# A change to a kernel

A Trainium2 kernel in raw Bass. Each change is traced through the code before it is run; then its result is given, and at the end why.

## The inputs

From the reference program:

~~~python
D_MODEL = 1024
BATCH = 1
SEQ = 512
DEPTH = 1
DEC_BATCH = 8
DEC_SEQ = 8
PAST_LEN = 4096
PAGE_SIZE = 128
HEAD_DIM = 64
N_HEADS_DIFF = 4
DIFF_V_DIM = 2 * HEAD_DIM
N_HEADS_DIL = 8
DIL_PAIRS = ((128, 1), (512, 4), (2048, 16))
WINDOW_MAX = 2048
Q_BLOCK = 128
D_FF = -(-8 * D_MODEL // (3 * 256)) * 256
ROPE_THETA = 10000.0
NORM_EPS = 1e-6
SUBLN_EPS = 1e-5
Q_A_COLS = N_HEADS_DIFF * 2 * HEAD_DIM
V_A_COLS = N_HEADS_DIFF * DIFF_V_DIM
QKV_B_COLS = N_HEADS_DIL * HEAD_DIM
QKV_COLS = 2 * Q_A_COLS + V_A_COLS + 3 * QKV_B_COLS
MIX_WIDTH = V_A_COLS + QKV_B_COLS
SPLIT_POINTS = (Q_A_COLS, 2 * Q_A_COLS, 2 * Q_A_COLS + V_A_COLS,
                2 * Q_A_COLS + V_A_COLS + QKV_B_COLS, 2 * Q_A_COLS + V_A_COLS + 2 * QKV_B_COLS)
SCALE = HEAD_DIM ** -0.5
kernel_name = "hymba_diff_dilated_decode_step"
_drawn_inputs = setup_inputs
def setup_inputs(seed: int = 0) -> dict:
    key = jax.random.key(seed)
    ks = jax.random.split(key, 24)
    f32 = jnp.float32
    n_pages = PAST_LEN // PAGE_SIZE
    n_pool = (5 * DEC_BATCH * n_pages + 3) // 4
    w_buf = min(WINDOW_MAX, PAST_LEN)
    def nrm(k, shape, scale=1.0):
        return scale * jax.random.normal(k, shape, f32)
    page_table = jax.random.permutation(ks[4], n_pool)[:DEC_BATCH * n_pages].reshape(DEC_BATCH, n_pages).astype(jnp.int32)
    return {
        "x_prompt": nrm(ks[0], (BATCH, SEQ, D_MODEL)),
        "x_sample": nrm(ks[1], (DEC_BATCH, DEC_SEQ, D_MODEL)),
        "cache_k_diff": nrm(ks[2], (DEPTH, n_pool, PAGE_SIZE, N_HEADS_DIFF, 2 * HEAD_DIM)),
        "cache_v_diff": nrm(ks[3], (DEPTH, n_pool, PAGE_SIZE, N_HEADS_DIFF, DIFF_V_DIM)),
        "page_table": page_table,
        "state_k_win": nrm(ks[5], (DEPTH, DEC_BATCH, w_buf, N_HEADS_DIL, HEAD_DIM)),
        "state_v_win": nrm(ks[6], (DEPTH, DEC_BATCH, w_buf, N_HEADS_DIL, HEAD_DIM)),
        "norm_attn_g": 1.0 + nrm(ks[7], (DEPTH, D_MODEL), 0.01),
        "w_in": nrm(ks[8], (DEPTH, D_MODEL, QKV_COLS), D_MODEL ** -0.5),
        "lambda_q1": nrm(ks[9], (DEPTH, HEAD_DIM), 0.1),
        "lambda_k1": nrm(ks[10], (DEPTH, HEAD_DIM), 0.1),
        "lambda_q2": nrm(ks[11], (DEPTH, HEAD_DIM), 0.1),
        "lambda_k2": nrm(ks[12], (DEPTH, HEAD_DIM), 0.1),
        "subln_g": 1.0 + nrm(ks[13], (DEPTH, DIFF_V_DIM), 0.01),
        "w_out": nrm(ks[14], (DEPTH, MIX_WIDTH, D_MODEL), MIX_WIDTH ** -0.5),
        "norm_ffn_g": 1.0 + nrm(ks[15], (DEPTH, D_MODEL), 0.01),
        "w_gate": nrm(ks[16], (DEPTH, D_MODEL, D_FF), D_MODEL ** -0.5),
        "w_up": nrm(ks[17], (DEPTH, D_MODEL, D_FF), D_MODEL ** -0.5),
        "w_down": nrm(ks[18], (DEPTH, D_FF, D_MODEL), D_FF ** -0.5),
        "norm_final_g": 1.0 + nrm(ks[19], (D_MODEL,), 0.01),
    }
def setup_inputs(seed=0):
    import zlib
    import numpy as np
    out = dict(_drawn_inputs(seed))
    spreads = {}
    factors = {'norm_attn_g': 5.638,
     'lambda_q1': 6.487,
     'lambda_k1': 8.0,
     'subln_g': 38.311,
     'norm_ffn_g': 32.178,
     'norm_final_g': 31.997,
     'lambda_q2': 8.0,
     'lambda_k2': 8.0}
    for name, (base, spread) in spreads.items():
        noise = np.random.default_rng([zlib.crc32(name.encode()), seed]).standard_normal(out[name].shape)
        drawn = base * np.exp(spread * noise) if base else spread * noise
        out[name] = __import__('jax').numpy.asarray(drawn.astype(out[name].dtype))
    for name, factor in factors.items():
        out[name] = (out[name] * factor).astype(out[name].dtype)
    return out
~~~

## The kernel

This version passes the check below. Parts that the changes do not touch are left out, as marked.

~~~python
import math
import numpy as np
import concourse.bass as bass
from concourse import mybir
F32 = mybir.dt.float32
F32R = mybir.dt.float32r
I32 = mybir.dt.int32
ALU = mybir.AluOpType
ACT = mybir.ActivationFunctionType
AX = mybir.AxisListType
ds = bass.ds
P = 128
D = 1024
KT = D // P
SEQ, DB, DT = 512, 8, 8
NS = DB * DT
NT = SEQ + NS
HALF = NT // 2
NBLK = 5
ROWS = [P, P, P, P, NS]
PAST, PAGE, NPAGES, NPOOL = 4096, 128, 32, 320
WBUF, QKVB = 2048, 512
FF = 2816
FT = FF // P
SCALE = 64 ** -0.5
LAMBDA_INIT = 0.8 - 0.6 * math.exp(-0.3 * 0)
EPS, SUB_EPS = 1e-6, 1e-5
NEG = -1e30
CW = 1408
DOWN_K = FT // 2
DIL = ((128, 1), (512, 4), (2048, 16))
C_COS, C_SIN = 0, NT
C_WMASK = 2 * NT
C_DMASK = C_WMASK + SEQ
C_ID = C_DMASK + SEQ
C_LW = C_ID + P
WPAGES = 10
C_MINI = C_LW + WPAGES * P
C_SECOND = C_MINI + 2 * DT
C_END = C_SECOND + 1
def log_count(delta):
    delta = np.asarray(delta)
    n = sum(((delta >= 0) & (delta <= w) & (delta % d == 0)).astype(np.int64) for w, d in DIL)
    return np.where(n > 0, np.log(np.maximum(n, 1)) / SCALE, NEG).astype(np.float32)
# ... lines 45 to 88 left out
    def landed(self, slots, b, g):
        per_seq = sum(n for n, q in zip(self.dmas, slots) if q == slots[g])
        so_far = sum(n for n, q in zip(self.dmas[:g + 1], slots) if q == slots[g])
        return b * (16 * per_seq) + 16 * so_far
    def pt_slot(self, q):
        return q % 2
    def before(self, slots, b, g):
        same = [q for q in range(g) if slots[q] == slots[g]]
        if same:
            return b, same[-1]
        return b - 1, max(q for q in range(self.groups) if slots[q] == slots[g])
def build(nc, ins, outs):
    from contextlib import ExitStack
    ctx = ExitStack()
    with ctx:
        cursor = [(nc.sbuf_base + 63) // 64 * 64]
        def region(nbytes):
            at = cursor[0]
            cursor[0] += nbytes
            return at
        def at(name, shape, offset, dt=F32):
            return nc.alloc_sbuf_tensor_at(name, shape, dt, offset=offset)
# ... lines 111 to 122 left out
        h_lo = at("h_lo", [P, KT, NT], h0 + KT * NT * 4, F32R)
        a0 = region(2 * FT * NT * 4)
        a_hi = at("a_hi", [P, FT, NT], a0, F32R)
        a_lo = at("a_lo", [P, FT, NT], a0 + FT * NT * 4, F32R)
        f0 = region(4 * NT * 4)
        ffn_tmp = at("ffn_tmp", [P, 4, NT], f0)
# ... lines 129 to 193 left out
        def psum(name, banks):
            return ctx.enter_context(nc.psum_tensor(name, [P, banks, 512], F32))
        main_ps = psum("main_ps", 4)
        tr_ps = psum("tr_ps", 2)
        o_ps = psum("o_ps", 2)
        def sem(name):
            return ctx.enter_context(nc.semaphore(name))
# ... lines 201 to 204 left out
        w_hi_done, w_lo_done, w_used = sem("w_hi_done"), sem("w_lo_done"), sem("w_used")
# ... lines 206 to 228 left out
        e_copied, e_t, e_added = sem("e_copied"), sem("e_t"), sem("e_added")
        sig_done, gate_done, act_done, ahi_done, alo_done = (
            sem("sig_done"), sem("gate_done"), sem("act_done"), sem("ahi_done"), sem("alo_done"))
        y_scaled, y_out = sem("y_scaled"), sem("y_out")
        w_in = ins["w_in"].rearrange("l (k p) c -> p (l k) c", p=P)
# ... lines 234 to 245 left out
        C_OUT, C_GU, C_DOWN, C_ALL = 24, 32, 32 + 2 * FT, 32 + 2 * FT + 16
        N_CONST = 11
        N_STORE = 2 * (2 + 1 + DB)
        UNITS = KT * SEQ // P
        waits_met = sem("waits_met")
        def norm_bank(blk, q):
            return (tr_ps[:, q], main_ps[:, q], main_ps[:, 2 + q])[blk % 3]
        def settle(engine):
            engine.sem_inc(waits_met, 1)
        def load(sp, kd, b, g, keys, first, ids):
# ... lines 256 to 258 left out
            sb, q = kd.before(slots, b, g)
            if not kd.window and g % 2 == 0:
                ids[:] = nc.values_load_multi_w_load_instructions(
                    page_ids[0:1, ds(b * NPAGES + 4 * g, 8)], engines=[sp.engine], min_val=0, max_val=NPOOL - 1,
                    skip_runtime_bounds_check_because="page_table holds numbers of pages in the pool")[1]
            if not (first and g == slot):
                if keys:
                    sp.wait_ge(kd.kt_done, (sb * kd.groups + (q + 1)) * 4)
                else:
                    sp.wait_ge(kd.pv_items, sb * kd.items + (q + 1))
                settle(sp)
            if not kd.window:
                for k in range(4):
                    sp.dma_start(ring[:, slot, k, :], cache[ds(ids[4 * (g % 2) + k], 1)].squeeze(0)).then_inc(landed[slot], 16)
# ... lines 273 to 279 left out
        def load_mini(sp, kd, b, par, keys):
            buf, landed = (k_mini, kd.kmini_landed) if keys else (v_mini, kd.vmini_landed)
            if kd.window:
                src = (kw_s if keys else vw_s)[ds(b, 1), WBUF - DT:WBUF, :].squeeze(0)
            else:
                src = (kd_s if keys else vd_s)[ds(b, 1), :, :].squeeze(0)
            sp.dma_start(buf[0:DT, par, :], src).then_inc(landed[par], 16)
        def sequences(engine, step, between):
            def in_order(kd, first):
                for b in range(first, 2):
                    for g in range(kd.items):
                        step(kd, b, b, g)
                with engine.Fori(1, DB // 2) as i:
                    for j in range(2):
                        for g in range(kd.items):
                            step(kd, i * 2 + j, j, g)
# ... lines 296 to 307 left out
        def has_keys(b):
            return not isinstance(b, int) or b < DB
        def lagged(kd, b, par, g, lag):
            back, item = (1, g - lag) if g >= lag else (2, g - lag + kd.items)
            if isinstance(b, int) and not 0 <= b - back < DB:
                return None
            return b - back, (par + back) % 2, item
        block = ctx.enter_context(nc.Block())
        @block.sync
        def _(sp):
            consts = ins["consts"]
            def chunk(n, j, dst_cols, src, first=False):
                if not first:
                    sp.wait_ge(w_lo_done, n - 1)
                sp.dma_start(w_raw[:, j, 0:dst_cols[0] * P].rearrange("p (k c) -> p k c", c=P), src)\
                    .then_inc(w_landed[j], 16)
            PIECES = 4
            rows = (WBUF - DT) // PIECES
            def shift_window(name, b, q):
                src = ins["state_" + name].rearrange("l b r h d -> (l b) r (h d)")
                dst = outs[name + "_sample"].rearrange("l b r h d -> (l b) r (h d)")
                sp.dma_start(dst[ds(b, 1), q * rows:(q + 1) * rows, :], src[ds(b, 1), DT + q * rows:DT + (q + 1) * rows, :])\
                    .then_inc(copy_done, 16)
            LATE = 4
# ... lines 332 to 341 left out
            def w_in_chunk(n):
                kind, s, t = n // 8, n % 8 // 4, n % 4
                chunk(n, n % 2, (KT,), view[:, :, s, kind, t * P:(t + 1) * P], first=n < 2)
# ... lines 345 to 361 left out
            def store(dst, src):
                sp.dma_start(dst, src).then_inc(new_kv_out, 16)
            def store_new(tok, names, n_evac):
                sp.wait_ge(tok_evac, n_evac)
                for s, (prompt, sample) in enumerate(names):
                    c = slice(512 * s, 512 * s + 512)
                    store(outs[prompt].rearrange("l o (b p) h d -> p (l o b) (h d)", p=P), tok[:, 0:4, c])
                    if s == 0:
                        store(outs[sample].rearrange("l b t h d -> (l b t) (h d)"), tok[0:NS, 4, c])
                    else:
                        dst = outs[sample].rearrange("l b t h d -> (l b) t (h d)")
                        for b in range(DB):
                            store(dst[b, WBUF - DT:WBUF, :], tok[b * DT:(b + 1) * DT, 4, c])
# ... lines 375 to 416 left out
            def gate_up_chunks(t, shifts=None):
                for j, w in enumerate((w_gate, w_up)):
                    chunk(C_GU + t * 2 + j, j, (KT,), w[:, :, ds(t * P, P)])
                    if shifts:
                        shift_window("v_win", shifts[0], shifts[1] + j)
            with sp.Fori(0, LATE) as i:
                for half in range(2):
                    gate_up_chunks(i * 2 + half, (i + (DB - LATE), 2 * half))
            with sp.Fori(2 * LATE, FT) as t:
                gate_up_chunks(t)
            with sp.Fori(0, KT) as m:
                chunk(C_DOWN + m * 2, 0, (DOWN_K,), w_down[:, 0:DOWN_K, ds(m * P, P)])
                chunk(C_DOWN + m * 2 + 1, 1, (DOWN_K,), w_down[:, DOWN_K:FT, ds(m * P, P)])
            yp = outs["y_prompt"].rearrange("o (b p) d -> p (o b) d", p=P)
            ys = outs["y_sample"].rearrange("b t d -> (b t) d")
# ... lines 432 to 438 left out
        def _(pool):
            nc.gpsimd.memset(ones[:, :], 1.0).then_inc(ones_set, 1)
            def split(n, j, width):
                pool.wait_ge(w_hi_done, n + 1)
                nc.gpsimd.tensor_tensor(w_lo[:, j, 0:width], w_raw[:, j, 0:width],
                                        w_hi[:, j, 0:width].bitcast(F32), ALU.subtract).then_inc(w_lo_done, 1)
# ... lines 445 to 462 left out
            def fetch_q(kd, b, j, first):
                if not first:
                    pool.wait_ge(kd.scored, (b - 1) * kd.items)
                settle(pool)
                for c in range(2):
                    rows = slice(64 * c, 64 * c + 64)
                    nc.gpsimd.tensor_copy(q_bd[rows, j, :, DT * c:DT * c + DT],
                                          qT[rows, kd.tile0:kd.tile0 + 4, ds(b * DT + SEQ, DT)])\
                        .then_inc(kd.q_ready, 1)
                    pool.wait_ge(kd.q_ready, b * 2 + (c + 1))
                    settle(pool)
            def head_scale(g):
                r = sub_r[g // 2][:, g % 2, :]
                pool.wait_ge(sub_rstd, 2 * g + 2)
                nc.gpsimd.tensor_tensor(r, r, oT[:, g, 0:SEQ], ALU.mult).then_inc(sub_rstd2, 1)
                pool.wait_ge(sub_rstd2, g + 1)
                nc.gpsimd.tensor_scalar(oT[:, g, 0:SEQ], r, g_sub8, None, ALU.mult).then_inc(sub_norm, 1)
# ... lines 480 to 495 left out
            with pool.Fori(C_DOWN // 2, C_ALL // 2) as i:
                for j in range(2):
                    split(i * 2 + j, j, DOWN_K * P)
        @block.tensor
        def _(pe):
            def product(n, j, act_hi, act_lo, kts, bank, start=True, stop=True, k0=0, gated=None):
                pe.wait_ge(w_lo_done, n + 1)
                for k in range(kts):
                    w = slice(k * P, k * P + P)
                    if gated:
                        pe.wait_ge(gated, k + 1)
                    for wt, act, at_first in ((w_hi, act_hi, True), (w_hi, act_lo, False), (w_lo, act_hi, False)):
                        for c in range(2):
                            last = nc.tensor.matmul(
                                main_ps[:, 2 * bank + c, 0:HALF], wt[:, j, w],
                                act[:, k0 + k, c * HALF:(c + 1) * HALF],
                                start=start and k == 0 and at_first,
                                stop=stop and k == kts - 1 and wt is w_lo)
                last.then_inc(w_used, 1)
                return last
            def tok_transposes(src, m_done):
                for blk in range(NBLK):
                    r = ROWS[blk]
                    dst = tr_ps[0:r, 0, blk * P:(blk + 1) * P] if blk < 4 else tr_ps[0:r, 1, 0:P]
                    last = nc.tensor.transpose(dst, src[:, blk * P:blk * P + r], ident[:, :])
                last.then_inc(m_done, 1)
            def norm_transposes(u, blk):
                r = ROWS[blk]
                pe.wait_ge(xn_done, u + 1)
                if blk >= 3:
                    pe.wait_ge(hlo_done, 2 * (u - 2))
                for kt in range(KT):
                    last = nc.tensor.transpose(norm_bank(blk, kt // 4)[:, (kt % 4) * P:(kt % 4) * P + r],
                                               xn[0:r, u % 2, kt * P:(kt + 1) * P], ident[0:r, 0:r])
                last.then_inc(xn_t, 1)
# ... lines 531 to 534 left out
            def proj(n, j, first=False):
                if not first:
                    pe.wait_ge(tile_free, n - 1)
                product(n, j, h_hi, h_lo, KT, j)
# ... lines 539 to 543 left out
            def turn(m, j, ready, count, first=False):
                pe.wait_ge(ready, count)
                if not first:
                    pe.wait_ge(tok_evac, m)
                tok_transposes(feat[:, j, :], tok_t)
# ... lines 549 to 560 left out
            def proj_v(n, j):
                pe.wait_ge(v_copied, n - 17)
                product(n, j, h_hi, h_lo, KT, j)
# ... lines 564 to 573 left out
            def scores(u):
                T, qb = divmod(u, 4)
                n = (qb + 1) * P
                if u >= 2:
                    pe.wait_ge(masked, u - 1)
                for c in range(2):
                    r = slice(64 * c, 64 * c + 64)
                    last = nc.tensor.matmul(main_ps[:, 2 * (u % 2) + c, 0:n], qT[r, T, qb * P:(qb + 1) * P],
                                            kT[r, T, 0:n], start=True, stop=True)
                last.then_inc(scores_done, 1)
            def transpose_weights(u):
                T, qb = divmod(u, 4)
                pe.wait_ge(weights, u + 1)
                if u >= 1:
                    pe.wait_ge(probs_t_evac, u)
                if u == UNITS // 2:
                    pe.wait_ge(sub_ms, 3)
                for c in range(2 if T >= 4 else 1):
                    for kb in range(qb + 1):
                        last = nc.tensor.transpose(tr_ps[:, c, kb * P:(kb + 1) * P],
                                                   prob[:, u % 4, c, kb * P:(kb + 1) * P], ident[:, :])
                last.then_inc(probs_t, 1)
            def weigh(u):
                T, qb = divmod(u, 4)
                pe.wait_ge(probs_t_evac, u + 1)
                if qb == 0 and T >= 2:
                    pe.wait_ge(o_evac, T - 1)
                    if T < 6:
                        pe.wait_ge(sub_sq_done, T - 1)
                cols = slice(qb * P, (qb + 1) * P)
                for c in range(2 if T >= 4 else 1):
                    for kb in range(qb + 1):
                        if T >= 4:
                            r = slice(64 * c, 64 * c + 64)
                            dst, w = o_ps[r, T % 2, cols], v_tok[:, kb, T * P + 64 * c:T * P + 64 * c + 64]
                        else:
                            dst, w = o_ps[:, T % 2, cols], v_tok[:, kb, T * P:(T + 1) * P]
                        last = nc.tensor.matmul(dst, w, probT[:, u % 2, c, kb * P:(kb + 1) * P],
                                                start=kb == 0, stop=kb == qb)
                last.then_inc(pv_done, 1)
            def sum_squares(g):
                pe.wait_ge(sub_sq_done, g + 1)
                if g:
                    pe.wait_ge(sub_ms, g)
                dst = tr_ps[:, 1, :]
                if g == 3:
                    pe.wait_ge(masked, UNITS - 1)
                    dst = main_ps[:, 0, :]
                nc.tensor.matmul(dst, ones[:, :], sub_sq[:, g % 2, :], start=True, stop=True).then_inc(sub_sum, 1)
            pe.wait_ge(kt_saved, KT)
            pe.wait_ge(rope_done, 2 * KT)
            pe.wait_ge(tok_evac, 2 * KT)
            for step in range(UNITS + 3):
                if step < UNITS:
                    scores(step)
                if 0 <= step - 2 < UNITS:
                    transpose_weights(step - 2)
                if step >= 3:
                    weigh(step - 3)
                if step in (9, 13, 17):
                    sum_squares((step - 9) // 4)
            sum_squares(3)
            def transpose_keys(kd, b, g):
                pe.wait_ge(kd.k_landed[kd.k_slot[g]], kd.landed(kd.k_slot, b, g))
                if g == 0 and not (isinstance(b, int) and b == 0):
                    pe.wait_ge(kd.mini_t_evac, b)
                for f in range(4):
                    if not (isinstance(b, int) and b == 0 and g == 0):
                        pe.wait_ge(kd.kt_dve if f % 2 else kd.kt_act, (b * kd.groups + g) * 2 + (f // 2 - 1))
                    for k in range(kd.sizes[g]):
                        last = nc.tensor.transpose(main_ps[:, f, k * P:(k + 1) * P],
                                                   k_ring[:, kd.k_slot[g], k, f * P:(f + 1) * P], ident[:, :])
                    last.then_inc(kd.kt_done, 1)
            def scores_bank(kd, b, q):
                if q >= 2:
                    pe.wait_ge(kd.s_evac, b * kd.items + (q - 1))
                elif not (isinstance(b, int) and b == 0):
                    pe.wait_ge(kd.s_evac, b * kd.items)
            def score_keys(kd, b, g, par):
                base = (b * kd.groups + g) * 2
                pe.wait_ge(kd.kt_act, base + 2)
                pe.wait_ge(kd.kt_dve, base + 2)
                scores_bank(kd, b, g)
                n = kd.sizes[g] * P
                for f in range(4):
                    last = nc.tensor.matmul(tr_ps[32 * f:32 * f + 32, g % 2, 0:n], q_bd[:, par, f, :],
                                            kt_sb[:, g % 2, f, 0:n], start=True, stop=True)
                last.then_inc(kd.scored, 1)
            def transpose_new_keys(kd, b, par):
                pe.wait_ge(kd.kmini_landed[par], (b - par) * 8 + 16)
                pe.wait_ge(kd.kt_act, (b * kd.groups + kd.groups) * 2 - 1)
                settle(pe)
                for f in range(4):
                    last = nc.tensor.transpose(main_ps[:, 0, f * DT:(f + 1) * DT], k_mini[0:DT, par, f * P:(f + 1) * P],
                                               ident[0:DT, 0:DT])
                last.then_inc(kd.mini_t, 1)
            def score_new_keys(kd, b, par):
                pe.wait_ge(kd.mini_t_evac, b + 1)
                scores_bank(kd, b, kd.groups)
                settle(pe)
                for f in range(4):
                    last = nc.tensor.matmul(tr_ps[32 * f:32 * f + 32, kd.groups % 2, 0:DT], q_bd[:, par, f, :],
                                            km_t[:, f, :], start=True, stop=True)
                last.then_inc(kd.scored, 1)
            def transpose_probs(kd, b, par, q):
                if q == 0:
                    pe.wait_ge(kd.exp_done, b + 1)
                if not (isinstance(b, int) and b == 0 and q == 0):
                    pe.wait_ge(kd.pt_evac, b * kd.items + q)
                settle(pe)
                if q < kd.groups:
                    for k in range(kd.sizes[q]):
                        c = sum(kd.sizes[:q]) * P + k * P
                        last = nc.tensor.transpose(o_ps[:, 0, k * P:(k + 1) * P], s_sb[:, par, c:c + P], ident[:, :])
                else:
                    last = nc.tensor.transpose(o_ps[0:DT, 0, 0:P], s_sb[:, par, kd.pages * P:kd.keys], ident[:, :])
                last.then_inc(kd.pt_done, 1)
            def weigh_values(kd, b, par, q):
                pe.wait_ge(kd.pt_evac, b * kd.items + (q + 1))
                if q == 0 and not (isinstance(b, int) and b == 0):
                    pe.wait_ge(kd.o_copied, b)
                if q < kd.groups:
                    slot = kd.v_slot[q]
                    pe.wait_ge(kd.v_landed[slot], kd.landed(kd.v_slot, b, q))
                    for k in range(kd.sizes[q]):
                        for f in range(4):
                            last = nc.tensor.matmul(o_ps[32 * f:32 * f + 32, 1, 0:P],
                                                    pt_sb[:, kd.pt_slot(q), k, 32 * f:32 * f + 32],
                                                    v_ring[:, slot, k, f * P:(f + 1) * P], start=q == 0 and k == 0, stop=False)
                else:
                    pe.wait_ge(kd.vmini_landed[par], (b - par) * 8 + 16)
                    settle(pe)
                    for f in range(4):
                        last = nc.tensor.matmul(o_ps[32 * f:32 * f + 32, 1, 0:P],
                                                pt_sb[0:DT, kd.pt_slot(q), 0, 32 * f:32 * f + 32],
                                                v_mini[0:DT, par, f * P:(f + 1) * P], start=False, stop=True)
                last.then_inc(kd.pv_items, 1)
            def turn_output(kd, b):
                pe.wait_ge(kd.o_scaled, b + 1)
                nc.tensor.transpose(o_ps[:, 1, P:2 * P], o_row[:, :], ident[:, :]).then_inc(kd.o_t, 1)
            def step(kd, b, par, g):
                if kd is win and isinstance(b, int) and b == 0 and g == 0:
                    pe.wait_ge(diff.mini_t_evac, DB)
                    pe.wait_ge(diff.kt_dve, DB * diff.groups * 2)
                    pe.wait_ge(diff.s_evac, DB * diff.items)
                if has_keys(b) and g == 0:
                    pe.wait_ge(kd.q_ready, b * 2 + 2)
                    settle(pe)
                ended = lagged(kd, b, par, g, 4)
                if ended and ended[2] == kd.items - 1:
                    turn_output(kd, ended[0])
                if has_keys(b):
                    if g < kd.groups:
                        transpose_keys(kd, b, g)
                    else:
                        transpose_new_keys(kd, b, par)
                values = lagged(kd, b, par, g, 3)
                if values:
                    weigh_values(kd, *values)
                probs_of = lagged(kd, b, par, g, 2)
                if probs_of:
                    transpose_probs(kd, *probs_of)
                if has_keys(b):
                    if g < kd.groups:
                        score_keys(kd, b, g, par)
                    else:
                        score_new_keys(kd, b, par)
            pe.wait_ge(o_evac, KT)
            pe.wait_ge(sub_ms, 4)
            def sum_sample_squares():
                pe.wait_ge(diff.o_copied, DB)
                pe.wait_ge(sub_sq_done, 5)
                pe.wait_ge(win.s_evac, win.items)
                nc.tensor.matmul(tr_ps[:, 1, 0:4 * NS], ones[:, :], sub_sq_s[:, :, :].rearrange("p g t -> p (g t)"),
                                 start=True, stop=True).then_inc(sub_sum, 1)
            sequences(pe, step, sum_sample_squares)
            def turn_back(e, j, first=False):
                pe.wait_ge(e_copied, e + 1)
                if not first:
                    pe.wait_ge(e_added, e)
                tok_transposes(y_feat[:, j, :], e_t)
            def out_tile(m, j, first=False):
                if m >= 2:
                    pe.wait_ge(e_copied, m - 1)
                product(m + C_OUT, j, h_hi, h_lo, KT, j, gated=mix_lo if first else None)
            out_tile(0, 0, True)
            out_tile(1, 1)
            turn_back(0, 0, True)
            for m in range(2, KT):
                out_tile(m, m % 2)
                turn_back(m - 1, (m - 1) % 2)
            turn_back(KT - 1, 1)
            pe.wait_ge(e_added, KT)
            for blk in range(NBLK):
                norm_transposes(NBLK + blk, blk)
            pe.wait_ge(hlo_done, 4 * NBLK)
            def gate_up(t, first=False):
                if not first:
                    pe.wait_ge(gate_done, t)
                product(t * 2 + C_GU, 0, h_hi, h_lo, KT, 0)
                if not first:
                    pe.wait_ge(act_done, t)
                product(t * 2 + (C_GU + 1), 1, h_hi, h_lo, KT, 1)
            gate_up(0, True)
            with pe.Fori(1, FT) as t:
                gate_up(t)
            pe.wait_ge(alo_done, FT)
            def down_tile(m, j, first=False):
                if not first:
                    pe.wait_ge(e_copied, m + (KT - 1))
                product(m * 2 + C_DOWN, 0, a_hi, a_lo, DOWN_K, j, stop=False)
                product(m * 2 + (C_DOWN + 1), 1, a_hi, a_lo, DOWN_K, j, start=False, k0=DOWN_K)
            down_tile(0, 0, True)
            down_tile(1, 1, True)
            turn_back(KT, 0)
            with pe.Fori(0, 3) as i:
                down_tile(i * 2 + 2, 0)
                turn_back(i * 2 + (KT + 1), 1)
                down_tile(i * 2 + 3, 1)
                turn_back(i * 2 + (KT + 2), 0)
            turn_back(2 * KT - 1, 1)
        @block.scalar
        def _(act):
            def norm_stats(u, blk):
                r = ROWS[blk]
                nc.scalar.activation(sq_junk[0:r, u % 2, :], x[0:r, blk, :], ACT.Square,
                                     accum_out=ss[0:r, u:u + 1]).then_inc(sumsq_done, 1)
            def norm_root(u, blk):
                r = ROWS[blk]
                act.wait_ge(meansq_done, u + 1)
                nc.scalar.activation(rms[0:r, u:u + 1], ms[0:r, u:u + 1], ACT.Sqrt).then_inc(rms_done, 1)
            def norm_hi(u, blk):
                r = ROWS[blk]
                act.wait_ge(xn_t, u + 1)
                for q in range(2):
                    nc.scalar.activation(h_hi[:, 4 * q:4 * q + 4, blk * P:blk * P + r],
                                         norm_bank(blk, q).rearrange("p (k c) -> p k c", k=4)[:, :, 0:r], ACT.Copy)\
                        .then_inc(hhi_done, 1)
            def split_hi(n, j, half, width=D, first=False):
                act.wait_ge(w_landed[j], half * 16 + 16)
                if not first:
                    act.wait_ge(w_used, n - 1)
                    act.wait_ge(w_lo_done, n - 1)
                nc.scalar.activation(w_hi[:, j, 0:width], w_raw[:, j, 0:width], ACT.Copy).then_inc(w_hi_done, 1)
            for blk in range(NBLK):
                act.wait_ge(x_in[blk], 16)
                if blk >= 2:
                    act.wait_ge(sumsq_done, blk - 1)
                norm_stats(blk, blk)
                if blk:
                    norm_root(blk - 1, blk - 1)
            norm_root(NBLK - 1, NBLK - 1)
            split_hi(0, 0, 0, first=True)
            split_hi(1, 1, 0, first=True)
            for blk in range(NBLK):
                norm_hi(blk, blk)
            act.wait_ge(lam_step, 2)
            nc.scalar.activation(lam_exp, lam_sum, ACT.Exp).then_inc(lam_e, 1)
            def rotate_halves(n, j, first=False):
                act.wait_ge(w_used, n + 1)
                if not first:
                    act.wait_ge(rope_done, n - 1)
                for q in range(4):
                    s = slice(32 * q, 32 * q + 32)
                    d = slice(32 * (q ^ 1), 32 * (q ^ 1) + 32)
                    last = nc.scalar.activation(rot[d, j, :].rearrange("p (c n) -> p c n", c=2),
                                                main_ps[s, 2 * j:2 * j + 2, 0:HALF], ACT.Copy)
                last.then_inc(rot_done, 1)
            def evac_tok(m, dst, t):
                act.wait_ge(tok_t, m + 1)
                nc.scalar.activation(dst[:, 0:4, ds(t * P, P)], tr_ps[:, 0, :].rearrange("p (b c) -> p b c", b=4), ACT.Copy)
                nc.scalar.activation(dst[0:NS, 4:5, ds(t * P, P)], tr_ps[0:NS, 1:2, 0:P], ACT.Copy).then_inc(tok_evac, 1)
            for n in (0, 1):
                split_hi(n + 2, n, 1)
                rotate_halves(n, n, True)
            with act.Fori(1, 4) as i:
                for j in range(2):
                    split_hi(i * 2 + (2 + j), j, i + 1)
                    rotate_halves(i * 2 + j, j)
            split_hi(10, 0, 5)
            rotate_halves(8, 0)
            with act.Fori(0, 3) as i:
                split_hi(i * 2 + 11, 1, i + 5)
                rotate_halves(i * 2 + 9, 1)
                evac_tok(i * 2, k_tok, i * 2)
                split_hi(i * 2 + 12, 0, i + 6)
                rotate_halves(i * 2 + 10, 0)
                evac_tok(i * 2 + 1, k_tok, i * 2 + 1)
            split_hi(17, 1, 8)
            rotate_halves(15, 1)
            evac_tok(6, k_tok, 6)
            evac_tok(7, k_tok, 7)
            def copy_v(t, j):
                act.wait_ge(w_used, t + 17)
                act.wait_ge(tok_t, t + 7)
                nc.scalar.activation(feat[:, j, :].rearrange("p (c n) -> p c n", c=2), main_ps[:, 2 * j:2 * j + 2, 0:HALF],
                                     ACT.Copy).then_inc(v_copied, 1)
            act.wait_ge(kt_saved, KT)
            split_hi(18, 0, 9)
            copy_v(0, 0)
            with act.Fori(0, 2) as i:
                split_hi(i * 2 + 19, 1, i + 9)
                copy_v(i * 2 + 1, 1)
                evac_tok(i * 2 + 8, v_tok, i * 2)
                split_hi(i * 2 + 20, 0, i + 10)
                copy_v(i * 2 + 2, 0)
                evac_tok(i * 2 + 9, v_tok, i * 2 + 1)
            split_hi(23, 1, 11)
            for t in (5, 6, 7):
                copy_v(t, t % 2)
                evac_tok(7 + t, v_tok, t - 1)
            evac_tok(15, v_tok, 7)
            def expo(u):
                n = (u % 4 + 1) * P
                act.wait_ge(neg_max, u + 1)
                for c in range(2):
                    k = 2 * (u % 4) + c
                    last = nc.scalar.activation(prob[:, u % 4, c, 0:n], prob[:, u % 4, c, 0:n], ACT.Exp,
                                                bias=pneg[:, k:k + 1], scale=SCALE, accum_out=pden[:, k:k + 1])
                last.then_inc(probs, 1)
            def evac_probs(u):
                n = (u % 4 + 1) * P
                act.wait_ge(probs_t, u + 1)
                if u >= 2:
                    act.wait_ge(pv_done, u - 1)
                c = 2 if u // 4 >= 4 else 1
                nc.scalar.activation(probT[:, u % 2, 0:c, 0:n], tr_ps[:, 0:c, 0:n], ACT.Copy).then_inc(probs_t_evac, 1)
            def evac_out(T):
                act.wait_ge(pv_done, T * 4 + 4)
                nc.scalar.activation(oT[:, T, 0:SEQ], o_ps[:, T % 2, :], ACT.Copy).then_inc(o_evac, 1)
                if T < 4:
                    if T >= 2:
                        act.wait_ge(sub_sum, T - 1)
                    nc.scalar.activation(sub_sq[:, T % 2, :], o_ps[:, T % 2, :], ACT.Square).then_inc(sub_sq_done, 1)
            for step in range(UNITS + 3):
                if 0 <= step - 2 < UNITS:
                    evac_probs(step - 2)
                if step < UNITS:
                    expo(step)
                if step >= 3 and (step - 3) % 4 == 3:
                    evac_out((step - 3) // 4)
            act.wait_ge(sub_ms, 4)
            for r in sub_r:
                nc.scalar.activation(r[:, :, :], r[:, :, :], ACT.Sqrt).then_inc(sub_rms, 1)
            def evac_keys(kd, b, g):
                for f in (0, 2):
                    act.wait_ge(kd.kt_done, (b * kd.groups + g) * 4 + (f + 1))
                    if kd is win and isinstance(b, int) and b == 0:
                        act.wait_ge(diff.scored, DB * diff.items)
                    if f == 0:
                        if g >= 2:
                            act.wait_ge(kd.scored, b * kd.items + (g - 1))
                        elif not (isinstance(b, int) and b == 0):
                            act.wait_ge(kd.scored, b * kd.items)
                    n = kd.sizes[g] * P
                    nc.scalar.activation(kt_sb[:, g % 2, f, 0:n], main_ps[:, f, 0:n], ACT.Copy).then_inc(kd.kt_act, 1)
            def evac_new_keys(kd, b):
                act.wait_ge(kd.mini_t, b + 1)
                nc.scalar.activation(km_t[:, :, :], main_ps[:, 0, 0:4 * DT].rearrange("p (f t) -> p f t", t=DT), ACT.Copy)\
                    .then_inc(kd.mini_t_evac, 1)
            def evac_probs_t(kd, b, q):
                act.wait_ge(kd.pt_done, b * kd.items + (q + 1))
                if q >= 2:
                    act.wait_ge(kd.pv_items, b * kd.items + (q - 1))
                elif not (isinstance(b, int) and b == 0):
                    act.wait_ge(kd.pv_items, b * kd.items + (q - 1 if kd.items % 2 == 0 else 0))
                if q < kd.groups:
                    n = kd.sizes[q]
                    dst, src = pt_sb[:, kd.pt_slot(q), 0:n, :], o_ps[:, 0, 0:n * P].rearrange("p (k c) -> p k c", c=P)
                else:
                    dst, src = pt_sb[0:DT, kd.pt_slot(q), 0, :], o_ps[0:DT, 0, 0:P]
                nc.scalar.activation(dst, src, ACT.Copy).then_inc(kd.pt_evac, 1)
            def exps(kd, b, par):
                act.wait_ge(kd.bias_done, b + 1)
                nc.scalar.activation(s_sb[:, par, 0:kd.keys], s_sb[:, par, 0:kd.keys], ACT.Exp, scale=SCALE,
                                     bias=s_bias[:, par:par + 1], accum_out=s_den[:, par:par + 1]).then_inc(kd.exp_done, 1)
            def step(kd, b, par, g):
                if has_keys(b):
                    if g < kd.groups:
                        evac_keys(kd, b, g)
                    else:
                        evac_new_keys(kd, b)
                probs_of = lagged(kd, b, par, g, 2)
                if probs_of:
                    evac_probs_t(kd, probs_of[0], probs_of[2])
                before = lagged(kd, b, par, g, 0)
                if g == 0 and before:
                    exps(kd, before[0], before[1])
                if kd is win and isinstance(b, int) and b == DB and g < 2:
                    act.wait_ge(win.scored, DB * win.items)
                    split_hi(24 + g, g, 12)
            act.wait_ge(w_lo_done, 24)
            def root_sample_squares():
                act.wait_ge(diff.o_written, DB)
                nc.scalar.activation(sub_sq_s[:, :, :], oT[:, 0:4, SEQ:NT], ACT.Square).then_inc(sub_sq_done, 1)
                act.wait_ge(sub_ms, 5)
                nc.scalar.activation(sub_r_s[:, :], sub_r_s[:, :], ACT.Sqrt).then_inc(sub_rms, 1)
            sequences(act, step, root_sample_squares)
            act.wait_ge(win.o_written, DB)
            act.wait_ge(sub_norm, 5)
            for g in range(KT):
                nc.scalar.activation(h_hi[:, g, :], oT[:, g, :], ACT.Copy).then_inc(mix_hi, 1)
            def copy_e(e, j, chunks, first=False):
                act.wait_ge(w_used, chunks)
                if not first:
                    act.wait_ge(e_t, e - 1)
                nc.scalar.activation(y_feat[:, j, :].rearrange("p (c n) -> p c n", c=2), main_ps[:, 2 * j:2 * j + 2, 0:HALF],
                                     ACT.Copy).then_inc(e_copied, 1)
            for e in range(KT):
                split_hi(e + 26, e % 2, 13 + e // 2)
                copy_e(e, e % 2, C_OUT + e + 1, e < 2)
            act.wait_ge(e_added, KT)
# ... lines 986 to 994 left out
            def sigmoid(t, j, first=False):
                act.wait_ge(w_used, t * 2 + (C_GU + 1))
                if not first:
                    act.wait_ge(act_done, t - 1)
                nc.scalar.activation(ffn_tmp[:, j, :].rearrange("p (c n) -> p c n", c=2), main_ps[:, 0:2, 0:HALF],
                                     ACT.Sigmoid).then_inc(sig_done, 1)
            def act_high(t, j):
                act.wait_ge(act_done, t + 1)
                nc.scalar.activation(a_hi[:, ds(t, 1), :].squeeze(1), ffn_tmp[:, 2 + j, :], ACT.Copy).then_inc(ahi_done, 1)
            def gate_turn(t, j, first=False, width=D):
                split_hi(t * 2 + (C_GU + 2), 0, t + (C_GU // 2 + 1), width)
                sigmoid(t, j, first)
                split_hi(t * 2 + (C_GU + 3), 1, t + (C_GU // 2 + 1), width)
                act_high(t, j)
            gate_turn(0, 0, True)
            gate_turn(1, 1, True)
            with act.Fori(1, FT // 2 - 1) as i:
                for j in range(2):
                    gate_turn(i * 2 + j, j)
            gate_turn(FT - 2, 0)
            gate_turn(FT - 1, 1, width=DOWN_K * P)
            act.wait_ge(alo_done, FT)
            def down_turn(m, j, last=False):
                if not last:
                    for c in range(2):
                        split_hi(m * 2 + (C_DOWN + 2 + c), c, m + (C_DOWN // 2 + 1), DOWN_K * P)
                copy_e(m + KT, j, m * 2 + (C_DOWN + 2))
            down_turn(0, 0)
# ... lines 1023 to 1039 left out
        def _(dve):
            V = nc.vector
            def norm_mean(u, blk):
                r = ROWS[blk]
                dve.wait_ge(sumsq_done, u + 1)
                V.tensor_scalar(ms[0:r, u:u + 1], ss[0:r, u:u + 1], 1.0 / D, EPS, ALU.mult, ALU.add).then_inc(meansq_done, 1)
            def norm_rstd(u, blk):
                r = ROWS[blk]
                dve.wait_ge(rms_done, u + 1)
                V.reciprocal(rstd[0:r, u:u + 1], rms[0:r, u:u + 1]).then_inc(rstd_done, 1)
                dve.wait_ge(rstd_done, u + 1)
            def norm_rows(u, blk):
                r = ROWS[blk]
                norm_rstd(u, blk)
                if blk >= 2:
                    dve.wait_ge(xn_t, u - 1)
                V.scalar_tensor_tensor(out=xn[0:r, u % 2, :], in0=x[0:r, blk, :], scalar=rstd[0:r, u:u + 1],
                                       in1=g_rows[0:r, :], op0=ALU.mult, op1=ALU.mult).then_inc(xn_done, 1)
            def norm_lo(u, blk):
                r = ROWS[blk]
                for q in range(2):
                    dve.wait_ge(hhi_done, 2 * u + q + 1)
                    s = (slice(None), slice(4 * q, 4 * q + 4), slice(blk * P, blk * P + r))
                    V.tensor_tensor(h_lo[s], norm_bank(blk, q).rearrange("p (k c) -> p k c", k=4)[:, :, 0:r],
                                    h_hi[s].bitcast(F32), ALU.subtract).then_inc(hlo_done, 1)
            def norm_blocks(u0):
                for blk in range(NBLK):
                    norm_mean(u0 + blk, blk)
                    if blk:
                        norm_rows(u0 + blk - 1, blk - 1)
                norm_lo(u0, 0)
                norm_rows(u0 + NBLK - 1, NBLK - 1)
                for blk in range(1, NBLK):
                    norm_lo(u0 + blk, blk)
# ... lines 1074 to 1087 left out
            def two(ap):
                return ap.rearrange("p (c n) -> p c n", c=2)
            def rope(n, j, dst):
                dve.wait_ge(rot_done, n + 1)
                V.tensor_tensor(two(dst), main_ps[:, 2 * j:2 * j + 2, 0:HALF], two(rope_cs[:, 0, :]), ALU.mult)\
                    .then_inc(tile_free, 1)
                V.tensor_tensor(rot[:, j, :], rot[:, j, :], rope_cs[:, 1, :], ALU.mult).then_inc(rope_sin, 1)
                dve.wait_ge(rope_sin, n + 1)
                dve.wait_ge(tile_free, n + 1)
                V.tensor_tensor(dst, dst, rot[:, j, :], ALU.add).then_inc(rope_done, 1)
# ... lines 1098 to 1139 left out
            def head_mean(g):
                dve.wait_ge(sub_sum, g + 1)
                src = main_ps[:, 0, :] if g == 3 else tr_ps[:, 1, :]
                V.tensor_scalar(sub_r[g // 2][:, g % 2, :], src, 1.0 / P, SUB_EPS, ALU.mult, ALU.add).then_inc(sub_ms, 1)
# ... lines 1144 to 1152 left out
            def evac_keys(kd, b, g):
                for f in (1, 3):
                    dve.wait_ge(kd.kt_done, (b * kd.groups + g) * 4 + (f + 1))
                    if kd is win and isinstance(b, int) and b == 0:
                        dve.wait_ge(diff.scored, DB * diff.items)
                    if f == 1:
                        if g >= 2:
                            dve.wait_ge(kd.scored, b * kd.items + (g - 1))
                        elif not (isinstance(b, int) and b == 0):
                            dve.wait_ge(kd.scored, b * kd.items)
                    n = kd.sizes[g] * P
                    V.tensor_copy(kt_sb[:, g % 2, f, 0:n], main_ps[:, f, 0:n]).then_inc(kd.kt_dve, 1)
            def keep_scores(kd, b, par, q):
# ... lines 1166 to 1168 left out
                elif kd is win and isinstance(b, int) and b == 1:
                    dve.wait_ge(diff.pt_done, DB * diff.items)
                if not (isinstance(b, int) and b < 2):
                    dve.wait_ge(kd.pt_done, (b - 2) * kd.items + (q + 1))
                settle(dve)
# ... lines 1174 to 1182 left out
            def find_bias(kd, b, par):
                dve.wait_ge(kd.s_evac, (b + 1) * kd.items)
                V.tensor_reduce(row_max, g_max[:, 0:kd.items], AX.X, ALU.max).then_inc(kd.row_max, 1)
                dve.wait_ge(kd.row_max, b + 1)
                V.tensor_scalar(s_bias[:, par:par + 1], row_max, -SCALE, None, ALU.mult).then_inc(kd.bias_done, 1)
            def scale_output(kd, b, par):
                dve.wait_ge(kd.exp_done, b + 1)
                V.reciprocal(s_rden, s_den[:, par:par + 1]).then_inc(kd.fac_done, 1)
                dve.wait_ge(kd.fac_done, b * 2 + 1)
                if kd.window:
                    V.tensor_copy(s_fac[:, 0:1], s_rden).then_inc(kd.fac_done, 1)
                else:
                    V.tensor_tensor(s_fac[:, 0:1], s_rden, sign, ALU.mult).then_inc(kd.fac_done, 1)
                dve.wait_ge(kd.fac_done, b * 2 + 2)
                dve.wait_ge(kd.pv_items, (b + 1) * kd.items)
                V.tensor_scalar(o_row[:, :], o_ps[:, 1, 0:P], s_fac[:, 0:1], None, ALU.mult).then_inc(kd.o_scaled, 1)
# ... lines 1199 to 1234 left out
            def norm_samples():
                dve.wait_ge(sub_sum, 5)
                V.tensor_scalar(sub_r_s[:, :], tr_ps[:, 1, 0:4 * NS], 1.0 / P, SUB_EPS, ALU.mult, ALU.add)\
                    .then_inc(sub_ms, 1)
                dve.wait_ge(sub_rms, 3)
                V.reciprocal(sub_r_s[:, :], sub_r_s[:, :]).then_inc(sub_rstd, 1)
                dve.wait_ge(sub_rstd, 9)
                V.scalar_tensor_tensor(out=oT[:, 0:4, SEQ:NT], in0=oT[:, 0:4, SEQ:NT], scalar=g_sub8,
                                       in1=sub_r_s[:, :].rearrange("p (g t) -> p g t", g=4), op0=ALU.mult, op1=ALU.mult)\
                    .then_inc(sub_norm, 1)
# ... lines 1245 to 1248 left out
            def residual(e, m):
                dve.wait_ge(e_t, e + 1)
                V.tensor_tensor(x[:, 0:4, ds(m * P, P)], x[:, 0:4, ds(m * P, P)],
                                tr_ps[:, 0, :].rearrange("p (b c) -> p b c", b=4), ALU.add)
                V.tensor_tensor(x[0:NS, 4:5, ds(m * P, P)], x[0:NS, 4:5, ds(m * P, P)], tr_ps[0:NS, 1:2, 0:P], ALU.add)\
                    .then_inc(e_added, 1)
# ... lines 1255 to 1258 left out
            def swiglu(t, j):
                dve.wait_ge(sig_done, t + 1)
                s = ffn_tmp[:, j, :]
                V.tensor_tensor(two(s), two(s), main_ps[:, 0:2, 0:HALF], ALU.mult).then_inc(gate_done, 1)
                dve.wait_ge(w_used, t * 2 + (C_GU + 2))
                dve.wait_ge(gate_done, t + 1)
                V.tensor_tensor(two(ffn_tmp[:, 2 + j, :]), two(s), main_ps[:, 2:4, 0:HALF], ALU.mult).then_inc(act_done, 1)
                dve.wait_ge(ahi_done, t + 1)
                V.tensor_tensor(a_lo[:, ds(t, 1), :].squeeze(1), ffn_tmp[:, 2 + j, :],
                                a_hi[:, ds(t, 1), :].squeeze(1).bitcast(F32), ALU.subtract).then_inc(alo_done, 1)
            swiglu(0, 0)
            swiglu(1, 1)
            with dve.Fori(1, FT // 2) as i:
                for j in range(2):
                    dve.wait_ge(alo_done, i * 2 + (j - 1))
                    swiglu(i * 2 + j, j)
            with dve.Fori(0, KT) as m:
# ... lines 1276 to 1285 left out
_INS = ["x_prompt", "x_sample", "cache_k_diff", "cache_v_diff", "page_table", "state_k_win", "state_v_win",
        "norm_attn_g", "w_in", "lambda_q1", "lambda_k1", "lambda_q2", "lambda_k2", "subln_g", "w_out",
        "norm_ffn_g", "w_gate", "w_up", "w_down", "norm_final_g"]
_OUTS = [("y_prompt", (1, 512, 1024)), ("y_sample", (8, 8, 1024)),
# ... lines 1290 to 1293 left out
def kernel(**inputs):
# ... lines 1295 to 1301 left out
    for name, a in arrays.items():
        ins[name[3:]] = nc.dram_tensor(name, a.shape, mybir.dt.from_np(a.dtype), kind="ExternalInput").ap()
    for name, shape in _OUTS:
        outs[name] = nc.dram_tensor(f"out_{name}", shape, F32, kind="ExternalOutput").ap()
# ... lines 1306 to 1309 left out
~~~

## The check

Each version is built for the chip and then run in the instruction-level simulator with its race detector on. The run must end, and the outputs must be finite and agree with the reference within bounds. A version can fail by a data race, a semaphore race, a deadlock, NaN or inf, wrong values, a read of memory that it has not written, or a refusal by the build. The simulator fills memory that was never written with NaN and refuses most reads of bytes that still belong to an earlier tile.

## Change 1, to the kernel above

~~~diff
--- before.py
+++ after.py
@@ -777,11 +777,15 @@
             gate_up(0, True)
             with pe.Fori(1, FT) as t:
                 gate_up(t)
-            pe.wait_ge(alo_done, FT)
             def down_tile(m, j, first=False):
-                if not first:
+                if first:
+                    pe.wait_ge(gate_done, FT)
+                    pe.wait_ge(alo_done, DOWN_K)
+                else:
                     pe.wait_ge(e_copied, m + (KT - 1))
                 product(m * 2 + C_DOWN, 0, a_hi, a_lo, DOWN_K, j, stop=False)
+                if first:
+                    pe.wait_ge(alo_done, FT)
                 product(m * 2 + (C_DOWN + 1), 1, a_hi, a_lo, DOWN_K, j, start=False, k0=DOWN_K)
             down_tile(0, 0, True)
             down_tile(1, 1, True)
~~~

### Trace

1. The diff is one hunk in the TensorE program.
 - The single `pe.wait_ge(alo_done, FT)` ahead of the down projection goes.
 - `down_tile(..., first=True)` gains waits of `gate_done >= 22` and `alo_done >= 11` (`DOWN_K = FT // 2`) before the first product, and `alo_done >= 22` before the second.
 - The non-first branch keeps its `e_copied` wait.
 - Touched: `a_hi`, `a_lo`, the four banks of `main_ps`, and the semaphores `gate_done`, `alo_done` and, by earlier timing, `w_used`. No shape or index changes.

2. Which operands does the early product read? `product(76, 0, a_hi, a_lo, 11, 0, stop=False)` has `k0=0`, so it reads k = 0..10. DVE's `swiglu(t)` writes `a_lo[:, t]` and increments `alo_done` on that instruction. The first trip gives 1, t = 10 gives 11, t = 21 gives 22. VectorE is strict FIFO, so 11 means rows 0..10 of `a_lo`.
 `a_hi[:, t]` comes from ACT, and DVE waits `ahi_done, t + 1` before its subtract, so 11 covers `a_hi` rows 0..10 too. The second product reads k = 11..21 behind `alo_done >= 22`. Both halves are written before they are read.

3. Can later writes hit the rows being read? While product 76 runs, ACT may write `a_hi[:, 21]` and DVE may write `a_lo[:, 21]`. Those are rows above 10, hence disjoint bytes. DVE's own read of `a_hi` is a read beside a read.

4. Does tile 0 collide in PSUM? With `bank` = 0, it writes `main_ps` banks 0 and 1. Their last gate content, t = 21, is read by `sigmoid(21, 1)` on ACT and by the first multiply of `swiglu(21)`. The multiply waits `sig_done >= 22`, and its own completion raises `gate_done` to 22. TensorE waits for 22, so both readers have finished.
 The second multiply of `swiglu(21)` may still read `main_ps[:, 2:4, 0:HALF]`, banks 2 and 3. The Trainium skill's PSUM page says an overlap of two engines is an error only on the same bank and quadrant; here the banks differ.

5. Does tile 1 collide? It has j = 1 and writes banks 2 and 3. TensorE reaches it only after tile 0's `alo_done >= 22`. DVE's last `alo_done` follows `ahi_done >= 22`, which follows ACT's `act_done >= 22`, the increment of the multiply that reads banks 2 and 3. That access is closed. Tile 1's own three waits are already met.

6. Accumulation: tile 0's first matmul on each bank carries `start`, and nothing else from TensorE enters banks 0 and 1 between the halves. The second half has `start=False`, so it adds. The pause for `alo_done >= 22` sits between two products and changes no flags.

7. Does the earlier product disturb weights? Chunk 76 is converted by `gate_turn(21, 1, width=DOWN_K * P)` through `split_hi(76, 0, ...)`, and the product waits `w_lo_done >= 77`. Chunk 77 goes to slot 1 after `w_used >= 76`, when chunk 75 is finished. Product 76 now raises `w_used` to 77 sooner. `split_hi(78, 0)` needs 77 and is also behind ACT's `act.wait_ge(alo_done, FT)`, so slot 0 is replaced only after its last reader. `copy_e(8, 0)` waits `w_used >= 78`, which the second product gives.

8. Can a wait be met by the wrong increment? `swiglu(21)` waits `w_used >= 76` and `sigmoid(21)` waits 75; both are targets for completed earlier chunks, and all increments come in TensorE order. `gate_done` and `alo_done` are each raised only by DVE, in order, and never fall in the printed lines. The target 11 names one increment.

9. Is there a cycle?
 - Before down tile 0 TensorE has issued chunks 74 and 75, so `w_used` reaches 76 without the down projection.
 - `gate_done` 22 needs `sigmoid(21)`, which sits behind `split_hi(76)`: it needs `w_used >= 75` and `w_lo_done >= 75`, both obtainable.
 - `w_lo_done` 77 comes from the Pool loop's first trip, i = 38, j = 0.
 - `alo_done` 22 needs `act_high(21)`, behind `split_hi(77)`, which needs `w_used >= 76` and `w_lo_done >= 76`. Neither needs product 76 or 77.
 No cycle appears. A middle trip, t = 10, is inside the unchanged loops.

10. Tiles 2 to 7 use the old branch: tile 2 waits `e_copied >= 9`, the copy of tile 0, before reusing banks 0 and 1. The left-out tails of the ACT and DVE programs do not decide anything found here.

11. No fault survives. The riskiest new access is tile 0's write of `main_ps` banks 0 and 1 while `swiglu(21)` is still in flight; `pe.wait_ge(gate_done, FT)` closes it, with `alo_done >= DOWN_K` closing the operand reads. The forecast is that the version should pass.

Verdict before the run: it passes the check (chance of passing: 95 in 100).

### Result

The version passed the check.

## Why change 1 passed

A near version failed with a data race:

~~~text
PsumBankConflict: PSUM bank conflict (core 0): PE WRITE(main_ps) and the earlier Activation READ(main_ps) both use PSUM bank 0, partitions 0-31, and nothing orders them: the earlier instruction is Activation instruction #705 and engine PE is only synchronized with Activation instructions through #704.
Prior Instruction I-10105 : ACT Activation wait:S[act_done]>=20 out=[dt.float32@ffn_tmp_62_set+576:[[2304, 128], [1, 576]]] in=[dt.float32@main_ps_set:[[2048, 128], [512, 2], [1, 288]], 0, 1, 0] func=ActivationFunctionType.Sigmoid  update:S[sig_done]++1
[cut]
~~~

From that version to this one:

~~~diff
--- before.py
+++ after.py
@@ -779,8 +779,9 @@
                 gate_up(t)
             def down_tile(m, j, first=False):
-                if not first:
+                if first:
+                    pe.wait_ge(gate_done, FT)
+                    pe.wait_ge(alo_done, DOWN_K)
+                else:
                     pe.wait_ge(e_copied, m + (KT - 1))
-                if first:
-                    pe.wait_ge(alo_done, DOWN_K)
                 product(m * 2 + C_DOWN, 0, a_hi, a_lo, DOWN_K, j, stop=False)
                 if first:
~~~

The easiest place to break was tile 0's first write to `main_ps` banks 0 and 1, while the last gate result may still be read there. `sigmoid(21, 1)` reads `main_ps[:, 0:2, 0:HALF]` on ACT, and the first multiply of `swiglu(21, 1)` reads it on DVE. That multiply waits `sig_done >= 22` and raises `gate_done` to 22 on completion, so `pe.wait_ge(gate_done, FT)` orders TensorE after both readers.

The near version held only `alo_done >= 11` at this place. Its message names a PE write and an Activation read of bank 0; the `wait:S[act_done]>=20` and the `Sigmoid` identify t = 21 from `act.wait_ge(act_done, t - 1)`. The line that differs is the `gate_done` wait.

The rule is in the message and on the PSUM skill page: two engines on one bank and quadrant must be ordered.

The rest holds too. Rows 0 to 10 of `a_hi` and `a_lo` are covered by `alo_done >= 11`, because DVE's subtract waits `ahi_done`. Banks 2 and 3 are entered by tile 1, after `alo_done >= 22`, which follows `act_done >= 22`. The simulator's pass does not settle the chip (not run).

The trace in hindsight. The forecast was right. Step 4 decided it: it followed `gate_done >= 22` back through `sig_done >= 22` to the Sigmoid, the very reader in the near version's message. The recounted values hold: chunks 74 and 75 for t = 21, chunks 76 and 77 for tile 0, `w_used` targets 75, 76 and 78, and `e_copied >= 9` for tile 2. Step 10 set aside the left-out tails of ACT and DVE; the pass closes that doubt for the simulated run, and the cycle question of step 9 likewise.

To carry over. When a wait before PSUM reuse is lowered so that work can start sooner, list every reader of each reused bank on each engine and check that a remaining wait covers the last one; a wait sized for the operands' rows need not cover the banks.
